# A change to a kernel

A Trainium2 kernel in Tile. Each change is traced through the code before it is run; then its result is given, and at the end why.

## The inputs

From the reference program:

~~~python
D_MODEL = 1024
BATCH = 1
SEQ = 1024
DEPTH = 1
CHUNK = 64
QBLK = 128
EPS = 1e-6
NEG = -1e30
SSM_WIDTH = D_MODEL
SSM_GROUP = 16
SSM_GROUPS = SSM_WIDTH // SSM_GROUP
SSM_STATE = 64
DT_MIN = 1e-3
DT_MAX = 1e-1
N_HEADS = 8
HEAD_DIM = 128
N_KV_HEADS = 2
Q_PER_KV = N_HEADS // N_KV_HEADS
ATT_WIDTH = N_HEADS * HEAD_DIM
KV_WIDTH = N_KV_HEADS * HEAD_DIM
IDX_HEADS = 16
IDX_DIM = 64
TOPK_MAX = 256
ROPE_THETA = 500000.0
ATT_ROT = HEAD_DIM // 4
IDX_ROT = IDX_DIM // 4
FFN_HIDDEN = -(-8 * D_MODEL // (3 * 256)) * 256
SPLIT_SIZES = (SSM_WIDTH, ATT_WIDTH, KV_WIDTH, KV_WIDTH, IDX_HEADS * IDX_DIM, IDX_DIM, IDX_HEADS, D_MODEL, D_MODEL)
IN_WIDTH = SSM_WIDTH + ATT_WIDTH + 2 * KV_WIDTH + IDX_HEADS * IDX_DIM + IDX_DIM + IDX_HEADS + 2 * D_MODEL
kernel_name = 'hybrid_s5_dsa_gated_block'
_drawn_inputs = setup_inputs
def setup_inputs(seed: int = 0) -> dict:
    key = jax.random.key(seed)
    ks = jax.random.split(key, 19)
    f32 = jnp.float32
    G, P, C = SSM_GROUPS, SSM_STATE, SSM_GROUP
    def nrm(k, shape, scale):
        return jax.random.normal(k, shape, f32) * scale
    x = nrm(ks[0], (BATCH, SEQ, D_MODEL), 1.0)
    norm1_g = 1.0 + nrm(ks[1], (DEPTH, D_MODEL), 0.02)
    w_in = nrm(ks[2], (DEPTH, D_MODEL, IN_WIDTH), D_MODEL ** -0.5)
    a_re = -0.5 * jnp.exp(nrm(ks[3], (DEPTH, G, P), 0.02))
    a_im = math.pi * jnp.arange(P, dtype=f32) + nrm(ks[4], (DEPTH, G, P), 0.02)
    log_dt = jax.random.uniform(ks[5], (DEPTH, G), f32, math.log(DT_MIN), math.log(DT_MAX))
    b_re = nrm(ks[6], (DEPTH, G, P, C), (2 * C) ** -0.5)
    b_im = nrm(ks[7], (DEPTH, G, P, C), (2 * C) ** -0.5)
    c_re = nrm(ks[8], (DEPTH, G, C, P), P ** -0.5)
    c_im = nrm(ks[9], (DEPTH, G, C, P), P ** -0.5)
    d_skip = nrm(ks[10], (DEPTH, G, C), 1.0)
    w_glu = nrm(ks[11], (DEPTH, SSM_WIDTH, SSM_WIDTH), SSM_WIDTH ** -0.5)
    w_branch_a = nrm(ks[12], (DEPTH, SSM_WIDTH, D_MODEL), SSM_WIDTH ** -0.5)
    w_branch_b = nrm(ks[13], (DEPTH, ATT_WIDTH, D_MODEL), ATT_WIDTH ** -0.5)
    w_out = nrm(ks[14], (DEPTH, D_MODEL, D_MODEL), D_MODEL ** -0.5)
    norm2_g = 1.0 + nrm(ks[15], (DEPTH, D_MODEL), 0.02)
    w_ffn_in = nrm(ks[16], (DEPTH, D_MODEL, 2 * FFN_HIDDEN), D_MODEL ** -0.5)
    w_ffn_out = nrm(ks[17], (DEPTH, FFN_HIDDEN, D_MODEL), FFN_HIDDEN ** -0.5)
    norm_f_g = 1.0 + nrm(ks[18], (D_MODEL,), 0.02)
    return {'x': x, 'norm1_g': norm1_g, 'w_in': w_in, 'a_re': a_re, 'a_im': a_im, 'log_dt': log_dt,
            'b_re': b_re, 'b_im': b_im, 'c_re': c_re, 'c_im': c_im, 'd_skip': d_skip, 'w_glu': w_glu,
            'w_branch_a': w_branch_a, 'w_branch_b': w_branch_b, 'w_out': w_out, 'norm2_g': norm2_g,
            'w_ffn_in': w_ffn_in, 'w_ffn_out': w_ffn_out, 'norm_f_g': norm_f_g}
def setup_inputs(seed=0):
    import zlib
    import numpy as np
    out = dict(_drawn_inputs(seed))
    spreads = {}
    factors = {'norm1_g': 5.656,
     'a_re': 8.0,
     'a_im': 2.877,
     'log_dt': 2.972,
     'b_re': 4.045,
     'b_im': 4.095,
     'c_re': 4.086,
     'c_im': 4.062,
     'norm2_g': 3.934,
     'norm_f_g': 2.908}
    for name, (base, spread) in spreads.items():
        noise = np.random.default_rng([zlib.crc32(name.encode()), seed]).standard_normal(out[name].shape)
        drawn = base * np.exp(spread * noise) if base else spread * noise
        out[name] = __import__('jax').numpy.asarray(drawn.astype(out[name].dtype))
    for name, factor in factors.items():
        out[name] = (out[name] * factor).astype(out[name].dtype)
    return out
~~~

## The kernel

This version passes the check below. Parts that the changes do not touch are left out, as marked.

~~~python
import math
from contextlib import ExitStack
import concourse.bass as bass
import concourse.tile as tile
from concourse import mybir
from concourse._compat import with_exitstack
F32 = mybir.dt.float32
F32R = mybir.dt.float32r
I32 = mybir.dt.int32
BF16 = mybir.dt.bfloat16
AF = mybir.ActivationFunctionType
OP = mybir.AluOpType
AX = mybir.AxisListType
PSUM = bass.MemoryType.PSUM
P = 128
D = 1024
L = 1024
KT = 8
EPS = 1e-6
NEG = -1e30
TOPK = 256
LIM = -4.9999996974480125e+29
FFN = 2816
FT = FFN // P
T_KI, T_V, T_U, T_Q, T_QI, T_GA, T_GB, T_GLU, T_BRA, T_BRB, T_OUT, T_FFN = (
    0, 3, 5, 13, 21, 29, 37, 45, 53, 61, 69, 77)
C2A, C2B = 0.0019352436065673828, 6.357301884918343e-08
I2PH, I2PL = 0.15911865234375, 3.629074853961356e-05
DBG = {}
@with_exitstack
def block_kernel(ctx, tc, xT, gv, wk, wfo, rope, s5s, s5b, s5c, ldt, dsk, cst, cm, out):
    nc = tc.nc
    V, S, G, PE, SP = nc.vector, nc.scalar, nc.gpsimd, nc.tensor, nc.sync
    def dbg(name, ap):
        if name in DBG:
            SP.dma_start(out=DBG[name], in_=ap)
    const = ctx.enter_context(tc.tile_pool(name="const", bufs=1))
    dram = ctx.enter_context(tc.tile_pool(name="dram", bufs=1, space=bass.MemoryType.DRAM))
    wp = ctx.enter_context(tc.tile_pool(name="wp", bufs=2))
    pg = ctx.enter_context(tc.tile_pool(name="pg", bufs=4, space=PSUM))
    px = ctx.enter_context(tc.tile_pool(name="px", bufs=4, space=PSUM))
    ident = const.tile([P, P], F32, name="ident")
    S.dma_start(out=ident, in_=cst[0])
    gvt = const.tile([P, 3, KT], F32, name="gvt")
    S.dma_start(out=gvt, in_=gv)
    ones = const.tile([P, 1], F32, name="ones")
    V.memset(ones, 1.0)
    def dm(eng, out, in_):
        eng.dma_start(out=out.bitcast(F32), in_=in_.bitcast(F32))
    def r32(ap):
        return ap.bitcast(F32)
    def load_w(t, kt=KT, src=None):
        raw = wp.tile([P, KT, P], F32, tag="raw", name="raw")
        SP.dma_start(out=raw[:, :kt], in_=wk[t] if src is None else src)
        hi = wp.tile([P, KT, P], F32R, tag="whi", name="whi")
        lo = wp.tile([P, KT, P], F32R, tag="wlo", name="wlo")
        S.copy(hi[:, :kt], raw[:, :kt])
        V.tensor_tensor(lo[:, :kt], raw[:, :kt], r32(hi[:, :kt]), op=OP.subtract)
        return hi, lo
    def rstd_bcast(pool, ss, dst, cols):
        n = (cols.stop - cols.start) // P
        sm = px.tile([P, 512], F32, tag="x", name="ssm")
        for j in range(n):
            PE.matmul(sm[:, j:j + 1], ss[:, cols.start + j * P:cols.start + (j + 1) * P], ones,
                      start=True, stop=True)
        v = pool.tile([P, 8], F32, tag="rs_v", name="rs_v")
        r = pool.tile([P, 8], F32, tag="rs_r", name="rs_r")
        t = pool.tile([P, 8], F32, tag="rs_t", name="rs_t")
        v, r, t = v[:, :n], r[:, :n], t[:, :n]
        V.tensor_scalar(v, sm[:, :n], 1.0 / D, EPS, op0=OP.mult, op1=OP.add)
        S.activation(t, v, AF.Sqrt)
        V.reciprocal(r, t)
        V.tensor_tensor(t, r, r, op=OP.mult)
# ... lines 74 to 84 stand in the diff
    for i in range(2, 8):
        off.append(off[-1] + P * (i + 1))
    mp = tc.alloc_tile_pool(name="mp", bufs=1)
    sc = mp.tile([P, off[-1]], F32, name="sc")
    seg = lambda i: sc[:, off[i - 2]:off[i - 1]]
# ... lines 90 to 103 stand in the diff
            ws = []
            for k in range(KT):
                x = xp.tile([P, L], F32, tag="x", name="x", bufs=4)
                (SP if k % 2 == 0 else S).dma_start(out=x, in_=xT[k * P:(k + 1) * P])
                if k < len(first_w):
                    ws.append(load_w(first_w[k]))
                xg = xp.tile([P, L], F32, tag="xg", name="xg", bufs=2)
                V.tensor_scalar(xg, x, gvt[:, 0, k:k + 1], None, op0=OP.mult)
                S.copy(h_hi[:, k], xg)
                V.tensor_tensor(h_lo[:, k], xg, r32(h_hi[:, k]), op=OP.subtract)
                if k == 0:
                    G.tensor_tensor(ss, x, x, op=OP.mult)
# ... lines 116 to 123 stand in the diff
    qscr = dram.tile([KT, P, 8, 2, P], F32R, name="qscr")
# ... lines 125 to 132 stand in the diff
    wq = ip.tile([P, 6, 16], F32, name="wq")
    def split(hi, lo, src):
        S.copy(hi, src)
        V.tensor_tensor(lo, src, r32(hi), op=OP.subtract)
    def split_rb(hi, lo, ps, c):
        t = ep.tile([P, 512], F32, tag="et", name="et")[:, :c.stop - c.start]
        V.tensor_tensor(t, ps, rb[:, c], op=OP.mult)
# ... lines 140 to 150 stand in the diff
                PE.matmul(ps, hi[:, k], act[1][:, k, c], start=False, stop=False)
                PE.matmul(ps, lo[:, k], act[0][:, k, c], start=False, stop=(k == KT - 1))
            evac(c, ps)
    H = (h_hi, h_lo)
    def hilo(width=L):
        hi = ep.tile([P, L], F32R, tag="eh", name="eh")
        lo = ep.tile([P, L], F32R, tag="el", name="el")
        return hi[:, :width], lo[:, :width]
    def table(tag, k, c):
        t = rp.tile([P, 512], F32, tag=tag, name=tag)[:, :c.stop - c.start]
        S.dma_start(out=t, in_=rope[k, :, c])
        return t
    def job_ki(ws):
        ra = rp.tile([P, L], F32, tag="t3", name="ra")
        def evac(c, ps):
            c0, s0 = table("t0", 0, c), table("t1", 1, c)
            G.tensor_tensor(c0, c0, rb[:, c], op=OP.mult)
            G.tensor_tensor(s0, s0, rb[:, c], op=OP.mult)
            xs = rp.tile([P, 512], F32, tag="t4", name="xs")
            V.tensor_tensor(ra[:, c], ps, c0, op=OP.mult)
            for q in range(4):
                o = q ^ 1
                S.copy(xs[32 * q:32 * q + 32], ps[32 * o:32 * o + 32])
            V.tensor_tensor(xs, xs, s0, op=OP.mult)
            V.tensor_tensor(ra[:, c], ra[:, c], xs, op=OP.add)
        gemm(ws, H, evac)
        dbg("t0", ra)
        hi, lo = hilo()
        split(hi, lo, ra)
        for part, t, kk in ((0, hi, ki1), (1, lo, ki2)):
            dm(SP, kk[0:64], t[64:128])
            dm(SP, kk[64:128], t[64:128])
# ... lines 183 to 189 stand in the diff
            t = split_rb(hi[:, c], lo[:, c], ps, c)
            if j == 0:
# ... lines 192 to 198 stand in the diff
                dm(SP, kscr[part, 1, 32:48], t[112:128])
            else:
                dm(SP, kscr[part, 1, 48:128], t[0:80])
        if j == 0:
            S.activation(wq.rearrange("p i h -> p (i h)"), pw[:, :96], AF.Copy, scale=0.25)
    def rope2(x1, x2, c, s):
        n = x1.shape[1]
        t1 = rp.tile([P, 512], F32, tag="t4", name="t1")[:, :n]
        t2 = rp.tile([P, 512], F32, tag="t5", name="t2")[:, :n]
        V.tensor_tensor(t1, x2, s, op=OP.mult)
        G.tensor_tensor(t2, x1, s, op=OP.mult)
        V.tensor_tensor(x1, x1, c, op=OP.mult)
        V.tensor_tensor(x1, x1, t1, op=OP.subtract)
        G.tensor_tensor(x2, x2, c, op=OP.mult)
        V.tensor_tensor(x2, x2, t2, op=OP.add)
    QC = [slice(256, 640), slice(640, 1024)]
    def heads_job(base, b1, b2, tab, chunks, w, t0, put):
        def jobs(b):
            xt = rp.tile([P, L], F32, tag=("t2" if b == b1 else "t3"), name="xt")[:, :w]
            gemm(load_w(base + b), H, lambda c, ps: V.tensor_tensor(xt[:, c.start - t0:c.stop - t0], ps, rb[:, c], op=OP.mult), chunks)
            state[b] = xt
            if b == b2:
                for c in chunks:
                    o = slice(c.start - t0, c.stop - t0)
                    rope2(state[b1][:, o], state[b2][:, o], table("t0", tab, c), table("t1", tab + 1, c))
                for bb in (b1, b2):
                    hi, lo = hilo(w)
                    split(hi, lo, state[bb])
                    put(bb, hi, lo)
        def plain(b):
            hi, lo = hilo(w)
            gemm(load_w(base + b), H,
                 lambda c, ps: split_rb(hi[:, c.start - t0:c.stop - t0], lo[:, c.start - t0:c.stop - t0], ps, c), chunks)
# ... lines 232 to 235 left out
    def put_qi(b, hi, lo):
        for part, t in ((0, hi), (1, lo)):
            dm(SP, qiscr[part, 8 * b:8 * b + 8].rearrange("d h t -> (d h) t"), t)
    def put_q(b, hi, lo):
        for part, t in ((0, hi), (1, lo)):
            dm(SP, qscr[:, 16 * b:16 * b + 16, :, part, :].rearrange("i d h t -> (d h) i t"),
               t.rearrange("p (i t) -> p i t", i=8))
    def job_u(b):
        o = ep.tile([P, L], F32, tag="eh", name="uo")
        gemm(load_w(T_U + b), H,
             lambda c, ps: S.copy(o.rearrange("p (s c) -> p s c", s=8)[:, :, c.start // 8:c.stop // 8],
                                  ps.rearrange("p (c s) -> p s c", s=8)))
        ov = o.rearrange("p (s c) -> p s c", s=8)
        G.tensor_tensor(ov, ov, rb.rearrange("p (c s) -> p s c", s=8), op=OP.mult)
        SP.dma_start(out=uscr[b].rearrange("s r c -> r s c"), in_=o.rearrange("p (s c) -> p s c", s=8))
# ... lines 251 to 257 stand in the diff
        gemm(load_w(T_V + d), H, lambda c, ps: V.tensor_tensor(o[:, c], ps, rb[:, c], op=OP.mult))
        hi, lo = hilo()
        for c in range(2):
            pv = px.tile([P, 512], F32, tag="x", name="pv")
            for j in range(4):
                PE.transpose(pv[:, j * P:(j + 1) * P], o[:, (4 * c + j) * P:(4 * c + j + 1) * P], ident)
            split(hi[:, c * 512:(c + 1) * 512], lo[:, c * 512:(c + 1) * 512], pv)
        for part, t in ((0, hi), (1, lo)):
            dm(SP, vscr[part, :, :, d * P:(d + 1) * P].rearrange("k p d -> p k d"),
               t.rearrange("p (k d) -> p k d", k=8))
    def pieces(i):
# ... lines 269 to 271 left out
        return [slice(j * w, (j + 1) * w) for j in range(n)]
    def job_idx(h):
        st = ip.tile([P, 768], F32R, tag="st", name="st", bufs=2)
        dm(SP, st, qiscr[:, :, h].rearrange("a d t -> (a d) t"))
        for i in range(2, 8):
            for c in pieces(i):
                n = c.stop - c.start
                ps = px.tile([P, 512], F32, tag="x", name="ips")[:, :n]
                r = ip.tile([P, 512], F32, tag="r", name="r", bufs=3)[:, :n]
                q = st[:, (i - 2) * P:(i - 1) * P]
                PE.matmul(ps, q, ki1[:, c], start=True, stop=False)
                PE.matmul(ps, q, ki2[:, c], start=False, stop=True)
                S.activation(r, ps, AF.Relu, scale=0.125)
                V.scalar_tensor_tensor(seg(i)[:, c], r, wq[:, i - 2, h:h + 1], seg(i)[:, c],
                                       op0=OP.mult, op1=OP.add)
# ... lines 287 to 289 left out
    scp = tc.alloc_tile_pool(name="scp", bufs=1, side="right")
# ... lines 291 to 305 left out
    def s5_consts():
        with tc.tile_pool(name="sct", bufs=1, side="right") as tp:
            n_t = [0]
            def T():
                n_t[0] += 1
                return tp.tile([P, GR], F32, name=f"c{n_t[0]}")
# ... lines 312 to 343 left out
            dt, x, th = T(), T(), T()
# ... lines 345 to 411 left out
            rl, p8, rest = T(), T(), T()
# ... lines 413 to 421 left out
    def s5_half(b, hf, sp, U):
# ... lines 423 to 426 left out
        W = [P, 4, P]
        def T(tag, bufs=1):
            return sp.tile(W, F32, tag=tag, name=tag, bufs=bufs)
# ... lines 430 to 432 left out
        SP.dma_start(out=bb, in_=s5b[:, :, gs])
        SP.dma_start(out=cc, in_=s5c[:, :, gs])
# ... lines 435 to 446 left out
        pt = px.tile(W, F32, tag="x", name="s5t")
        for g in range(4):
            PE.transpose(pt[:, g], bt[:, g].rearrange("p s c -> p (s c)"), ident)
        S.copy(ba, pt)
        pk = px.tile(W, F32, tag="x", name="s5k")
        for g in range(4):
            PE.matmul(pk[:16, g], bt[:, g, 7], ct1[:, g, 0:8], start=True, stop=True)
        kt = sp.tile([16, 4, P], F32, tag="kt", name="kt")
        dd = sp.tile([16, 4, 16], F32, tag="dd", name="dd")
        V.tensor_tensor(dd, dk[:, gs, None].to_broadcast([16, 4, 16]),
                        ident[:16, None, :16].to_broadcast([16, 4, 16]), op=MU)
        S.copy(kt[:, :, 16:], pk[:16, :, 16:])
        V.tensor_tensor(kt[:, :, :16], pk[:16, :, :16], dd, op=AD)
        tp = toep[hf]
        for s_ in range(8):
            SP.dma_start(out=tp[16 * s_:16 * s_ + 16, :, 16 * s_:], in_=kt[:, :, :P - 16 * s_])
        yield
        t1, t2, t3 = T("t1"), T("t2"), T("t3")
        cb = cvec[:, None, :].to_broadcast(W)
        gt(t1, cb, qh[:, gs, None].to_broadcast(W), op=MU)
        gt(t2, cb, ql[:, gs, None].to_broadcast(W), op=MU)
        gt(t3, t1, t2, op=AD)
        V.tensor_scalar(t3, t3, MAGIC, MAGIC, op0=AD, op1=SU)
        gt(t1, t1, t3, op=SU)
        gt(t1, t1, t2, op=AD)
        sn, cs = T("sn"), T("cs")
        V.tensor_scalar(t1, t1, 0.5, -0.5, op0=OP.min, op1=OP.max)
        S.activation(t2, t1, AF.Abs)
        S.activation(sn, t1, AF.Sin, scale=tps)
        S.activation(cs, t2, AF.Sin, scale=-TWO_PI_S, bias=hpi)
        yield
        pa = px.tile(W, F32, tag="x", name="s5a")
        for g in range(4):
            PE.matmul(pa[:, g], ba[:, g], U[:, hf * 4 + g], start=True, stop=True)
        a1, a2 = T("a1", 2), T("a2", 2)
        V.tensor_tensor(a1, pa, cs, op=MU)
        V.tensor_tensor(a2[:64], pa[64:], sn[64:], op=MU)
        V.tensor_tensor(a2[64:], pa[:64], sn[:64], op=MU)
        gt(a1, a1, a2, op=SU)
        for g in range(4):
            V.tensor_tensor_scan(a1[:, g], r8[:, g0 + g:g0 + g + 1].to_broadcast([P, P]), a1[:, g], 0.0,
                                 op0=MU, op1=AD)
        V.tensor_tensor(a2[:64], a1[64:], sn[64:], op=MU)
        V.tensor_tensor(a2[64:], a1[:64], sn[:64], op=MU)
        gt(a1, a1, cs, op=MU)
        gt(a1, a1, a2, op=AD)
        yield
        py = px.tile(W, F32, tag="x", name="s5y")
        for g in range(4):
            PE.matmul(py[:, g], tp[:, g], U[:, hf * 4 + g], start=True, stop=False)
            PE.matmul(py[:, g, 1:], ct1[:, g, 1:9], a1[:, g, :P - 1], start=False, stop=True)
        ys = sp.tile(W, F32, tag="ys", name="ys")
        S.copy(ys, py)
        SP.dma_start(out=yscr[b][:, hf * 4:hf * 4 + 4], in_=ys)
        yield
    def s5_batch(b, sp):
        U = sp.tile([P, 8, P], F32, tag="U", name="U", bufs=1)
        SP.dma_start(out=U, in_=uscr[b].rearrange("s (ci g) c -> (s ci) g c", g=8))
        for hf in range(2):
            yield from s5_half(b, hf, sp, U)
    def topk():
        bits = tk.tile([P, 6], I32, name="bits")
        cand = tk.tile([P, 6], I32, name="cand")
        flip = tk.tile([P, 6], I32, name="flip")
        cnt = tk.tile([P, 6], F32, name="cnt")
        thr = tk.tile([P, 6], F32, name="thr")
        junk = tk.tile([P, L], BF16, name="junk")
        zero = tk.tile([P, 1], F32, name="zero")
        V.memset(zero, 0.0)
        def count(t, op=OP.is_ge):
            for i in range(2, 8):
                n = P * (i + 1)
                V.tensor_scalar(junk[:, :n], seg(i), t[:, i - 2:i - 1], None, op0=op, op1=OP.add,
                                accum_out=cnt[:, i - 2:i - 1])
        V.memset(thr, 0.0)
        count(thr)
        V.tensor_scalar(bits, cnt, TOPK - 0.5, -1.0, op0=OP.is_lt, op1=OP.mult)
        yield
        for k in range(30, -1, -1):
            V.tensor_scalar(cand, bits, 1 << k, None, op0=OP.bitwise_xor)
            count(cand.bitcast(F32))
            V.tensor_scalar(flip, cnt, TOPK - 0.5, float(1 << k), op0=OP.is_ge, op1=OP.mult)
            V.tensor_tensor(bits, bits, flip, op=OP.bitwise_xor)
            yield
        V.tensor_scalar(thr, bits.bitcast(F32), LIM, None, op0=OP.max)
# ... lines 532 to 539 stand in the diff
            V.tensor_scalar(cnt[:, i - 2:i - 1], cnt[:, i - 2:i - 1], -1.0, float(TOPK), op0=OP.mult, op1=OP.add)
            V.scalar_tensor_tensor(eq[:, :n], pre[:, :n], cnt[:, i - 2:i - 1], eq[:, :n],
                                   op0=OP.is_le, op1=OP.mult)
            V.scalar_tensor_tensor(x, x, -1.0, eq[:, :n], op0=OP.add, op1=OP.add)
# ... lines 544 to 551 stand in the diff
            V.tensor_tensor(t[:, c], t[:, c], sg[:, c], op=OP.mult)
# ... lines 553 to 560 stand in the diff
        gt_ = gate_in(0, m)
        def evac(c, ps):
            V.tensor_tensor(gt_[:, c], ps, gt_[:, c], op=OP.mult)
        gemm(load_w(T_BRA + m), ya, evac)
        SP.dma_start(out=mascr[m], in_=gt_)
    def attn(i, g, kk, vv, at, ob):
        nk = P * (i + 1)
        scale = 1.0 / math.sqrt(128.0)
        q = at.tile([P, 4, 2, P], F32R, tag="q", name="q", bufs=2)
        dm(SP, q, qscr[i, :, 4 * g:4 * g + 4])
        mask = cmz[:, P * (1 - i):] if i < 2 else seg(i)
# ... lines 572 to 578 stand in the diff
                PE.matmul(ps, q[:, h, 0], kk[:, 0, g, c], start=True, stop=False)
                PE.matmul(ps, q[:, h, 0], kk[:, 1, g, c], start=False, stop=False)
                PE.matmul(ps, q[:, h, 1], kk[:, 0, g, c], start=False, stop=True)
                V.tensor_tensor_reduce(p[:, c], ps, mask[:, c], scale=scale,
                                       scalar=(-3e38 if n == 0 else mx[:, h, n - 1:n]),
                                       op0=OP.add, op1=OP.max, accum_out=mx[:, h, n:n + 1])
            n = len(pc)
            V.tensor_scalar(mx[:, h, 2:3], mx[:, h, n - 1:n], -1.0, None, op0=OP.mult)
            S.activation(p[:, :nk], p[:, :nk], AF.Exp, bias=mx[:, h, 2:3], accum_out=mx[:, h, 3:4])
            V.reciprocal(mx[:, h, 3:4], mx[:, h, 3:4])
            V.tensor_scalar(p[:, :nk], p[:, :nk], mx[:, h, 3:4], None, op0=OP.mult)
            pr.append(p)
            yield
        po = pg.tile([P, 512], F32, tag="g", name="po")
        for kb in range(i + 1):
            pt = pg.tile([P, 512], F32, tag="g", name="pt")
# ... lines 595 to 601 stand in the diff
            PE.matmul(po, vv[:, 0, kb, d], tl, start=False, stop=False)
# ... lines 603 to 614 stand in the diff
            V.tensor_tensor(gt_[:, c], gt_[:, c], ma[:, c], op=OP.add)
# ... lines 616 to 622 stand in the diff
            add_sq(x2[:, m, c], ss[:, c], m == 0)
        gemm(load_w(T_OUT + m), mg, evac)
    def add_sq(x, ss, first):
# ... lines 626 to 636 stand in the diff
        def evac(c, ps):
            V.tensor_tensor(sl[:, c], sl[:, c], ps, op=OP.mult)
            split(hi[:, c], lo[:, c], sl[:, c])
        gemm(load_w(T_FFN + FT + j), tiles, evac)
        return hi, lo
    def job_fout(m, k0, acts, x2, ss):
        n = len(acts)
        hi, lo = load_w(0, n, wfo[m][:, k0:k0 + n])
        for c in HALVES:
            ps = pg.tile([P, 512], F32, tag="g", name="g")
            for k in range(n):
                PE.matmul(ps, hi[:, k], acts[k][0][:, c], start=(k == 0), stop=False)
                PE.matmul(ps, hi[:, k], acts[k][1][:, c], start=False, stop=False)
                PE.matmul(ps, lo[:, k], acts[k][0][:, c], start=False, stop=(k == n - 1))
            V.tensor_tensor(x2[:, m, c], ps, x2[:, m, c], op=OP.add)
            if ss is not None:
                add_sq(x2[:, m, c], ss[:, c], m == 0)
    def drain(it):
# ... lines 655 to 673 stand in the diff
    def chain(*gs):
        for g in gs:
            yield from g
# ... lines 677 to 733 stand in the diff
    if "ao" in DBG:
        dm(SP, DBG["ao"][0], ob[0])
        dm(SP, DBG["ao"][1], ob[1])
    mgp = tc.alloc_tile_pool(name="mgp", bufs=1, side="right")
    mg = (mgp.tile([P, KT, L], F32R, name="mg_hi"), mgp.tile([P, KT, L], F32R, name="mg_lo"))
# ... lines 739 to 744 stand in the diff
    ss = xp2.tile([P, L], F32, name="ss2")
    rb = xp2.tile([P, L], F32, name="rb2")
    for m in range(8):
        job_out(m, mg, x2, ss)
    mgp.release()
# ... lines 750 to 758 stand in the diff
    k0 = 0
    for n in (6, 6, 5, 5):
        acts = [job_ffn(k0 + j, h2, act) for j in range(n)]
        for m in range(8):
# ... lines 763 to 777 stand in the diff
    f = np.float32
    a = {k: np.asarray(v) for k, v in inputs.items()}
    w = a["w_in"][0]
    C = _COLS
    d_k = lambda h, lo, hi: [C["k"] + h * 128 + d for d in range(lo, hi)]
    ki_order = list(range(8)) + list(range(16, 40)) + list(range(8, 16)) + list(range(40, 64))
    t0 = (d_k(0, 0, 16) + d_k(1, 0, 16) + d_k(0, 16, 32) + d_k(1, 16, 32) + [C["ki"] + d for d in ki_order])
# ... lines 785 to 788 left out
    cols = t0 + t1 + t2 + list(range(C["v"], C["v"] + 256))
    cols += [C["u"] + j for j in perm_u]
    cols += [C["q"] + h * 128 + d for d in range(128) for h in range(8)]
    cols += [C["qi"] + h * 64 + d for d in ki_order for h in range(16)]
    cols += list(range(C["ga"], C["ga"] + 1024)) + list(range(C["gb"], C["gb"] + 1024))
    pu = np.array(perm_u)
    mats = [w[:, cols], a["w_glu"][0][pu][:, pu], a["w_branch_a"][0][pu], a["w_branch_b"][0], a["w_out"][0],
            a["w_ffn_in"][0]]
    big = np.concatenate(mats, axis=1)
    nt = big.shape[1] // 128
    wk = np.ascontiguousarray(big.reshape(8, 128, nt, 128).transpose(2, 1, 0, 3))
    wfo = np.ascontiguousarray(a["w_ffn_out"][0].reshape(22, 128, 8, 128).transpose(2, 1, 0, 3))
    xT = np.ascontiguousarray(a["x"][0].T)
# ... lines 802 to 811 left out
    c0 = np.concatenate([ca, ca, ca, ca, ci, one, ci, one])
# ... lines 813 to 829 left out
    return dict(xT=xT, gv=gv, wk=wk, wfo=wfo, rope=rope, s5s=s5s, s5b=s5b, s5c=s5c, ldt=ldt, dsk=dsk,
                cst=cst, cm=cm)
# ... lines 832 to 844 left out
~~~

## The check

Each version is built for the chip and then run in the instruction-level simulator with its race detector on. The run must end, and the outputs must be finite and agree with the reference within bounds. A version can fail by a data race, a semaphore race, a deadlock, NaN or inf, wrong values, a read of memory that it has not written, or a refusal by the build. The simulator fills memory that was never written with NaN and refuses most reads of bytes that still belong to an earlier tile. Tile gives a tile its slot at its first write; tiles of one tag take their slots in the order in which the code first writes them, while other ready work may be reordered; a deadlock over slots is found when the kernel is built.

## Change 1, to the kernel above

~~~diff
--- before.py
+++ after.py
@@ -74,11 +74,13 @@
         V.tensor_tensor(t, t, v, op=OP.mult)
         V.tensor_scalar(t, t, -0.5, 1.5, op0=OP.mult, op1=OP.add)
         V.tensor_tensor(r, r, t, op=OP.mult)
-        bc = px.tile([P, 512], F32, tag="x", name="bc")
-        for j in range(n):
-            PE.matmul(bc[:, j * P:(j + 1) * P], r[:, j:j + 1].to_broadcast([P, P]), ident,
-                      start=True, stop=True)
-        S.copy(dst[:, cols], bc[:, :n * P])
+        for j0 in range(0, n, 4):
+            w = min(4, n - j0)
+            bc = px.tile([P, 512], F32, tag="x", name="bc")
+            for j in range(w):
+                PE.matmul(bc[:, j * P:(j + 1) * P], r[:, j0 + j:j0 + j + 1].to_broadcast([P, P]), ident,
+                          start=True, stop=True)
+            S.copy(dst[:, cols.start + j0 * P:cols.start + (j0 + w) * P], bc[:, :w * P])
     H0, H1 = slice(0, 512), slice(512, 1024)
     HALVES = [H0, H1]
     off = [0]
@@ -90,14 +92,11 @@
     cmz = mp.tile([P, 256], F32, name="cmz")
     V.memset(cmz[:, :P], 0.0)
     S.dma_start(out=cmz[:, P:], in_=cm)
-    G.memset(sc, 0.0)
-    for i in range(2, 8):
-        G.tensor_tensor(seg(i)[:, i * P:], seg(i)[:, i * P:], cmz[:, P:], op=OP.add)
     tk = tc.alloc_tile_pool(name="tk", bufs=1)
     hp = tc.alloc_tile_pool(name="hp", bufs=1)
     h_hi = hp.tile([P, KT, L], F32R, name="h_hi")
     h_lo = hp.tile([P, KT, L], F32R, name="h_lo")
-    rb = hp.tile([P, L], F32, name="rb")
+    rb = mp.tile([P, L], F32, name="rb")
     def head(first_w):
         with tc.tile_pool(name="xp", bufs=1, side="right") as xp:
             ss = xp.tile([P, L], F32, name="ss")
@@ -116,8 +115,7 @@
                 else:
                     S.activation(x, x, AF.Square)
                     G.tensor_tensor(ss, ss, x, op=OP.add)
-            for c in HALVES:
-                rstd_bcast(xp, ss, rb, c)
+            rstd_bcast(xp, ss, rb, slice(0, L))
         return ws
     kscr = dram.tile([2, 2, P, L], F32R, name="kscr")
     vscr = dram.tile([2, KT, P, 256], F32R, name="vscr")
@@ -125,8 +123,10 @@
     qiscr = dram.tile([2, 64, 16, 768], F32R, name="qiscr")
     gscr = dram.tile([2, KT, P, L], F32, name="gscr")
     mascr = dram.tile([KT, P, L], F32, name="mascr")
+    oscr = dram.tile([2, P, 8, 5 * P], F32R, name="oscr")
     uscr = [dram.tile([8, P, P], F32, name=f"uscr{b}") for b in range(8)]
     yscr = [dram.tile([P, 8, P], F32, name=f"yscr{b}") for b in range(8)]
+    ep = tc.alloc_tile_pool(name="ep", bufs=2, side="right")
     ip = tc.alloc_tile_pool(name="ip", bufs=1, side="right")
     ki1 = ip.tile([P, L], F32R, name="ki1")
     ki2 = ip.tile([P, L], F32R, name="ki2")
@@ -140,11 +140,11 @@
         S.copy(hi, t)
         G.tensor_tensor(lo, t, r32(hi), op=OP.subtract)
         return t
-    def gemm(ws, act, evac, chunks=HALVES):
+    def gemm(ws, act, evac, chunks=HALVES, pool=None):
         hi, lo = ws
         for c in chunks:
             n = c.stop - c.start
-            full = pg.tile([P, 512], F32, tag="g", name="g")
+            full = px.tile([P, 512], F32, tag="x", name="gx") if pool else pg.tile([P, 512], F32, tag="g", name="g")
             ps = full[:, :n]
             for k in range(KT):
                 PE.matmul(ps, hi[:, k], act[0][:, k, c], start=(k == 0), stop=False)
@@ -183,7 +183,7 @@
             for q in range(2):
                 for h in range(2):
                     dm(SP, kscr[part, h, 16 * q:16 * q + 16], t[32 * q + 16 * h:32 * q + 16 * h + 16])
-    def job_kn(j, ws):
+    def job_kn(j, ws, pool=None):
         hi, lo = hilo()
         pw = px.tile([P, 512], F32, tag="x", name="pw") if j == 0 else None
         def evac(c, ps):
@@ -192,7 +192,7 @@
                 for i in range(max(2, c.start // P), c.stop // P):
                     PE.transpose(pw[:, (i - 2) * 16:(i - 1) * 16], t[:16, i * P - c.start:(i + 1) * P - c.start],
                                  ident[:16, :16])
-        gemm(ws, H, evac)
+        gemm(ws, H, evac, pool=pool)
         for part, t in ((0, hi), (1, lo)):
             if j == 0:
                 dm(SP, kscr[part, 0, 32:128], t[16:112])
@@ -251,7 +251,6 @@
     def job_gate(w, m):
         o = ep.tile([P, L], F32, tag="eh", name="go")
         gemm(load_w((T_GA, T_GB)[w] + m), H, lambda c, ps: S.copy(o[:, c], ps))
-        G.tensor_tensor(o, o, rb, op=OP.mult)
         SP.dma_start(out=gscr[w, m], in_=o)
     def job_v(d):
         o = ep.tile([P, L], F32, tag="eh", name="vo")
@@ -532,8 +531,8 @@
         for i in range(2, 8):
             n = P * (i + 1)
             x, t = seg(i), thr[:, i - 2:i - 1]
-            eq = cp.tile([P, L], F32, tag="c0", name="eq")
-            pre = cp.tile([P, L], F32, tag="c1", name="pre")
+            eq = ep.tile([P, L], F32, tag="eh", name="eq")
+            pre = ep.tile([P, L], F32, tag="el", name="pre")
             V.tensor_scalar(eq[:, :n], x, t, None, op0=OP.is_equal)
             V.tensor_tensor_scan(pre[:, :n], eq[:, :n], zero.to_broadcast([P, n]), 0.0, op0=OP.add, op1=OP.add)
             V.tensor_scalar(x, x, t, None, op0=OP.is_gt, op1=OP.add, accum_out=cnt[:, i - 2:i - 1])
@@ -544,8 +543,8 @@
             V.tensor_scalar(x, x, -NEG, None, op0=OP.mult)
             yield
     def job_glu(m, ya):
-        t = cp.tile([P, L], F32, tag="c0", name="yt")
-        sg = cp.tile([P, L], F32, tag="c1", name="sg")
+        t = ep.tile([P, L], F32, tag="eh", name="yt")
+        sg = ep.tile([P, L], F32, tag="el", name="sg")
         def evac(c, ps):
             S.activation(sg[:, c], ps, AF.Sigmoid)
             V.tensor_tensor(t[:, c], r32(y_hi[:, m, c]), r32(y_lo[:, m, c]), op=OP.add)
@@ -553,8 +552,9 @@
             split(ya[0][:, m, c], ya[1][:, m, c], t[:, c])
         gemm(load_w(T_GLU + m), (y_hi, y_lo), evac)
     def gate_in(w, m):
-        t = cp.tile([P, L], F32, tag="c0", name="gate")
+        t = ep.tile([P, L], F32, tag="eh", name="gate")
         SP.dma_start(out=t, in_=gscr[w, m])
+        G.tensor_tensor(t, t, rb, op=OP.mult)
         S.activation(t, t, AF.Sigmoid)
         return t
     def job_bra(m, ya):
@@ -572,7 +572,7 @@
         mx = at.tile([P, 4, 4], F32, tag="mx", name="mx", bufs=2)
         pr = []
         for h in range(4):
-            p = at.tile([P, L], F32, tag="p", name="p", bufs=8)
+            p = at.tile([P, L], F32, tag="p", name="p", bufs=6)
             pc = pieces(i)
             for n, c in enumerate(pc):
                 ps = px.tile([P, 512], F32, tag="x", name="sps")[:, :c.stop - c.start]
@@ -595,7 +595,7 @@
             for h in range(4):
                 PE.transpose(pt[:, h * P:(h + 1) * P], pr[h][:, kb * P:(kb + 1) * P], ident)
             th = at.tile([P, 512], F32R, tag="th", name="th", bufs=2)
-            tl = at.tile([P, 512], F32R, tag="tl", name="tl", bufs=2)
+            tl = at.tile([P, 512], F32R, tag="tl", name="tl", bufs=1)
             split(th, tl, pt)
             d = slice(g * P, (g + 1) * P)
             PE.matmul(po, vv[:, 0, kb, d], th, start=(kb == 0), stop=False)
@@ -603,12 +603,19 @@
             PE.matmul(po, vv[:, 1, kb, d], th, start=False, stop=(kb == i))
             if kb % 2:
                 yield
-        split(ob[0][:, 4 * g:4 * g + 4, i * P:(i + 1) * P], ob[1][:, 4 * g:4 * g + 4, i * P:(i + 1) * P],
-              po.rearrange("p (h t) -> p h t", h=4))
+        ov = po.rearrange("p (h t) -> p h t", h=4)
+        if ob is None:
+            sh = at.tile([P, 4, P], F32R, tag="sh", name="sh")
+            sl = at.tile([P, 4, P], F32R, tag="sl", name="sl")
+            split(sh, sl, ov)
+            for part, t in ((0, sh), (1, sl)):
+                dm(SP, oscr[part, :, 4 * g:4 * g + 4, (i - 3) * P:(i - 2) * P], t)
+        else:
+            split(ob[0][:, 4 * g:4 * g + 4, i * P:(i + 1) * P], ob[1][:, 4 * g:4 * g + 4, i * P:(i + 1) * P], ov)
         yield
     def job_brb(m, ob, mg):
         gt_ = gate_in(1, m)
-        ma = cp.tile([P, L], F32, tag="c1", name="ma")
+        ma = ep.tile([P, L], F32, tag="el", name="ma")
         SP.dma_start(out=ma, in_=mascr[m])
         def evac(c, ps):
             V.tensor_tensor(gt_[:, c], ps, gt_[:, c], op=OP.mult)
@@ -616,7 +623,7 @@
             split(mg[0][:, m, c], mg[1][:, m, c], gt_[:, c])
         gemm(load_w(T_BRB + m), ob, evac)
     def job_out(m, mg, x2, ss):
-        xt = cp.tile([P, L], F32, tag="c0", name="xt")
+        xt = ep.tile([P, L], F32, tag="eh", name="xt")
         SP.dma_start(out=xt, in_=xT[m * P:(m + 1) * P])
         def evac(c, ps):
             V.tensor_tensor(x2[:, m, c], ps, xt[:, c], op=OP.add)
@@ -626,11 +633,11 @@
         if first:
             S.activation(ss, x, AF.Square)
         else:
-            sq = cp.tile([P, 512], F32, tag="sq", name="sq")
+            sq = ep.tile([P, 512], F32, tag="et", name="sq")
             S.activation(sq, x, AF.Square)
             V.tensor_tensor(ss, ss, sq, op=OP.add)
     def job_ffn(j, tiles, act):
-        sl = cp.tile([P, L], F32, tag="c0", name="sl")
+        sl = ep.tile([P, L], F32, tag="eh", name="sl")
         gemm(load_w(T_FFN + j), tiles, lambda c, ps: S.activation(sl[:, c], ps, AF.Silu))
         hi = act.tile([P, L], F32R, tag="ah", name="ah")
         lo = act.tile([P, L], F32R, tag="al", name="al")
@@ -655,19 +662,18 @@
         for _ in it:
             pass
     s5_consts()
-    ep = tc.alloc_tile_pool(name="ep", bufs=2, side="right")
-    w0, w1 = head([T_KI, T_KI + 1])
-    s5_consts()
+    w0, w1, w2 = head([T_KI, T_KI + 1, T_KI + 2])
     rp = tc.alloc_tile_pool(name="rp", bufs=1, side="right")
     job_ki(w0)
     job_kn(0, w1)
-    job_kn(1, load_w(T_KI + 2))
+    job_kn(1, w2, px)
     job_u(0)
     qi = heads_job(T_QI, 0, 4, 4, QC, 768, 256, put_qi)
     qq = heads_job(T_Q, 0, 1, 2, HALVES, L, 0, put_q)
     for j in qi[:2] + qq[:2]:
         j()
     rp.release()
+    s5_consts()
     sp = tc.alloc_tile_pool(name="sp", bufs=1, side="right")
     main = qi[2:] + [lambda b=b: job_u(b) for b in range(1, 8)] + [lambda d=d: job_v(d) for d in range(2)] + qq[2:]
     main += [lambda w=w, m=m: job_gate(w, m) for w in range(2) for m in range(8)]
@@ -677,57 +683,74 @@
     s5 = chain(*[s5_batch(b, sp) for b in range(8)])
     idx = chain(*[job_idx(h) for h in range(16)])
     tkg = topk()
+    G.memset(sc, 0.0)
+    for i in range(2, 8):
+        G.tensor_tensor(seg(i)[:, i * P:], seg(i)[:, i * P:], cmz[:, P:], op=OP.add)
+    def gelu_in():
+        for b in range(8):
+            yl = ep.tile([P, 8, P], F32, tag="eh", name="yl")
+            yg = ep.tile([P, P, 8], F32, tag="el", name="yg")
+            SP.dma_start(out=yl, in_=yscr[b].rearrange("(s co) g c -> (co g) s c", s=8))
+            S.activation(yg.rearrange("p c s -> p s c"), yl, AF.Gelu_apprx_tanh)
+            split(y_hi[:, b], y_lo[:, b], yg.rearrange("p c s -> p (c s)"))
+            yield
+    yp = None
     for j, f in enumerate(main):
         f()
         if j >= 2:
             next(s5, None)
             next(s5, None)
+            if j % 3:
+                next(s5, None)
         if j >= 6:
             next(idx, None)
             next(idx, None)
         if j >= 22:
             next(tkg, None)
-    drain(s5)
-    drain(idx)
-    dbg("sc", sc)
-    sp.release()
-    ep.release()
-    scp.release()
-    ip.release()
-    cp = tc.alloc_tile_pool(name="cp", bufs=2, side="right")
-    yp = tc.alloc_tile_pool(name="yp", bufs=1, side="right")
-    y_hi = yp.tile([P, KT, L], F32R, name="y_hi")
-    y_lo = yp.tile([P, KT, L], F32R, name="y_lo")
-    for b in range(8):
-        yl = cp.tile([P, 8, P], F32, tag="c0", name="yl")
-        yg = cp.tile([P, P, 8], F32, tag="c1", name="yg")
-        SP.dma_start(out=yl, in_=yscr[b].rearrange("(s co) g c -> (co g) s c", s=8))
-        S.activation(yg.rearrange("p c s -> p s c"), yl, AF.Gelu_apprx_tanh)
-        ygf = yg.rearrange("p c s -> p (c s)")
-        split(y_hi[:, b], y_lo[:, b], ygf)
+        if j == 28:
+            drain(s5)
+            drain(idx)
+            sp.release()
+            scp.release()
+            ip.release()
+            yp = tc.alloc_tile_pool(name="yp", bufs=1, side="right")
+            y_hi = yp.tile([P, KT, L], F32R, name="y_hi")
+            y_lo = yp.tile([P, KT, L], F32R, name="y_lo")
+            gel = gelu_in()
+        if j > 28:
+            next(gel, None)
+    drain(gel)
     hp.release()
     yap = tc.alloc_tile_pool(name="yap", bufs=1)
     ya = (yap.tile([P, KT, L], F32R, name="ya_hi"), yap.tile([P, KT, L], F32R, name="ya_lo"))
     for m in range(8):
         job_glu(m, ya)
         next(tkg, None)
-    yp.release()
-    for m in range(8):
-        job_bra(m, ya)
+        next(tkg, None)
         next(tkg, None)
     drain(tkg)
-    dbg("mask", sc)
-    yap.release()
-    tk.release()
-    op_ = tc.alloc_tile_pool(name="op", bufs=1)
-    ob = (op_.tile([P, 8, L], F32R, name="o_hi"), op_.tile([P, 8, L], F32R, name="o_lo"))
+    yp.release()
     at = tc.alloc_tile_pool(name="at", bufs=1, side="right")
     kk = at.tile([P, 2, 2, L], F32R, name="kk")
     vv = at.tile([P, 2, KT, 256], F32R, name="vv")
     for part in range(2):
         dm(SP, kk[:, part], kscr[part].rearrange("h d t -> d h t"))
         dm(SP, vv[:, part], vscr[part].rearrange("k p d -> p k d"))
-    for i in range(8):
+    spilled = (7, 6, 5, 4, 3)
+    early = chain(*[attn(i, g, kk, vv, at, None) for i in spilled for g in range(2)])
+    for m in range(8):
+        job_bra(m, ya)
+        for _ in range(10):
+            next(early, None)
+    drain(early)
+    yap.release()
+    op_ = tc.alloc_tile_pool(name="op", bufs=1)
+    ob = (op_.tile([P, 8, L], F32R, name="o_hi"), op_.tile([P, 8, L], F32R, name="o_lo"))
+    i0 = min(spilled)
+    for part in range(2):
+        for h in range(0, 8, 4):
+            dm(SP, ob[part][:, h:h + 4, i0 * P:], oscr[part, :, h:h + 4])
+    for i in (2, 1, 0):
         for g in range(2):
             drain(attn(i, g, kk, vv, at, ob))
     at.release()
@@ -739,6 +762,7 @@
     for m in range(8):
         job_brb(m, ob, mg)
     op_.release()
+    tk.release()
     mp.release()
     xp2 = tc.alloc_tile_pool(name="xp2", bufs=1)
     x2 = xp2.tile([P, KT, L], F32, name="x2")
@@ -750,9 +774,9 @@
     h2p = tc.alloc_tile_pool(name="h2p", bufs=1)
     h2 = (h2p.tile([P, KT, L], F32R, name="h2_hi"), h2p.tile([P, KT, L], F32R, name="h2_lo"))
     for c in HALVES:
-        rstd_bcast(cp, ss, rb, c)
+        rstd_bcast(ep, ss, rb, c)
         for k in range(KT):
-            t = cp.tile([P, 512], F32, tag="sq", name="nt")
+            t = ep.tile([P, 512], F32, tag="et", name="nt")
             V.scalar_tensor_tensor(t, x2[:, k, c], gvt[:, 1, k:k + 1], rb[:, c], op0=OP.mult, op1=OP.mult)
             split(h2[0][:, k, c], h2[1][:, k, c], t)
     act = tc.alloc_tile_pool(name="act", bufs=7, side="right")
@@ -763,15 +787,15 @@
             job_fout(m, k0, acts, x2, ss if k0 + n == FT else None)
         k0 += n
     for c in HALVES:
-        rstd_bcast(cp, ss, rb, c)
+        rstd_bcast(ep, ss, rb, c)
         for k in range(KT):
-            t = cp.tile([P, 512], F32, tag="sq", name="nt")
+            t = ep.tile([P, 512], F32, tag="et", name="nt")
             V.scalar_tensor_tensor(t, x2[:, k, c], gvt[:, 2, k:k + 1], rb[:, c], op0=OP.mult, op1=OP.mult)
             SP.dma_start(out=out[k * P:(k + 1) * P, c], in_=t)
     act.release()
     h2p.release()
     xp2.release()
-    cp.release()
+    ep.release()
 _COLS = {"u": 0, "q": 1024, "k": 2048, "v": 2304, "qi": 2560, "ki": 3584, "wi": 3648, "ga": 3664, "gb": 4688}
 def lay_out(inputs):
     import numpy as np
~~~

### Trace

1. The diff in order.
- `rstd_bcast`: broadcast looped in groups of four columns, one `px` "x" bank each.
- `sc` memset and causal add moved from the top to after `tkg = topk()`.
- `rb` moves from `hp` to `mp`.
- `head`: one `rstd_bcast` call with `slice(0, L)`.
- New DRAM `oscr` [2,128,8,640]; `ep` allocated earlier, on the right, before `ip`.
- `gemm`/`job_kn`: optional `px` bank.
- `job_gate` drops the `rb` multiply; `gate_in` gains it.
- Tags `c0/c1/sq` of `cp` become `eh/el/et` of `ep`.
- `attn`: "p" bufs 8 to 6, "tl" 2 to 1, spill path when `ob is None`.
- Driver: three weights from `head`, `s5_consts` moved, third S5 step, early pool release at j == 28, `gelu_in`, early attention, reload of `ob`, `tk` released later, `cp` gone.

2. `rstd_bcast` with n = 8. `sm[:, j:j + 1]` writes columns 0..7 of one bank, each `start=True, stop=True`. The Trainium skill's PSUM page says `first_mm` clears bits, not data, so earlier columns survive. `v`, `r`, `t` are [P, 8] and `[:, :8]` fits. j0 = 0 gives w = 4 and destination columns 0..511; j0 = 4 gives 512..1023. With c = H1, n = 4: j0 = 0, destination 512..1023. Indices close.

3. `head([T_KI, T_KI + 1, T_KI + 2])`: `load_w` uses tags "raw", "whi", "wlo" in `wp` with `bufs=2`. Three loads precede any gemm in code order. Trip k = 0 takes slot 0, k = 1 slot 1, k = 2 needs slot 0 of "whi". Its earlier holder, w0, is released only after `job_ki(w0)`, which is written later. Does the third load stall something `job_ki` needs? The load's writes of "whi" and "wlo" are `S.copy(hi...)` on ScalarE and `V.tensor_tensor(lo...)` on VectorE. The skill states ScalarE and VectorE queues are strict FIFO. After k = 2 come `S.copy(h_hi[:, 2], xg)` through `h_hi[:, 7]`, which `job_ki`'s matmuls read over all k. If issue followed code order strictly, that would be a cycle: w2 waits for w0's last matmul, which waits for `h_hi[:, 7]`, queued behind w2's copy.

4. The same question under Tile's scheduler. It uses a priority heap and takes a slot at first write; other ready work may be reordered ahead of a write that has no slot. The `h_hi` copies for k = 2..7 depend only on x and `xg`, not on w2, so they can be scheduled while w2's copy is pending. "raw" for w2 takes slot 0 once w0's copies have read it. Within "whi", w2 follows w0 and w1 in order, so tag order is kept. `job_ki`'s gemm needs `pg`, H, w0, then `rb` from `head`: none needs w2. w0 then frees at the end of `job_ki`'s gemm, w2 loads, `job_kn(0, w1)` and `job_kn(1, w2, px)` follow. No tag has a later tile that must precede: the next user of "raw" after w2 is `job_u(0)`, written after. x with bufs=4 and xg with bufs=2 are freed by `h_hi`, `h_lo` and `ss` work alone. The pool `xp` closes on release of those tiles, none held by w2. No cycle remains.

5. Right-side stack. Order now: `s5_consts` pool needs `scp`, printed as `scp = tc.alloc_tile_pool(... side="right")` after `ip`. Right: ep, ip, scp. `head` opens xp above and closes it; `rp` opens and is released; `s5_consts` opens sct and closes; then sp. At j == 28: `sp.release()`, `scp.release()`, `ip.release()` is last-in first-out above ep. yp sits on ep; at replaces yp; mgp then act follow; ep last. Left: mp, tk, hp; hp out, yap in; yap out, op in; op, tk, mp out; then xp2, h2p. Stack order holds.

6. `s5_consts()` is called twice in the new text: the hunk's context line `s5_consts()` after `drain` is printed without a minus, followed by `-    ep = ...`, `w0, w1 = head`, `-    s5_consts()`. The before text thus has two calls, one before `head` and one after; the new one has one before and one after `rp.release()`. Both fill tiles of `scp` through `sct`, and the names made by `T()` recur in a fresh pool. A doubled call was in the passing code, and a rewrite before any reader in `s5_batch` gives the same values. `ep` was formerly allocated between; now it precedes both.

7. `sc` and `rb`. `mp` lives until after `job_brb`, so `rb` stays alive for `gate_in(0, m)` and `gate_in(1, m)`. `rb = xp2.tile(... "rb2")` rebinds the enclosing variable. `gate_in` is closed over `rb`, but every call traces before that rebinding. First reads of `rb` come after `head`. `seg(i)` is first read by the causal add right after the memset at driver start, then by `job_idx` at j ≥ 6. Writers precede readers.

8. j == 28 drain. `main` is qi[2:] (6), u (7), v (2), qq[2:] (6 if qq has 8), gates 16: 37. `qi` users: 6, so all 21 qi/u/v/qq jobs end at j = 20. s5 batch b = 0 begins at j = 2; steps per batch: 2 halves × 4 yields = 8. Steps through job j: j = 2 gives 3, j = 3 gives 2, j = 4 and 5 give 3 each. Batch b needs uscr[b], written by `job_u(b)` at main index 5 + b. Batch 1's U load traces at step 9: j = 2..5 total 11, so step 9 falls at j = 5, before `job_u(1)` at index 6. Then `SP.dma_start(out=U, in_=uscr[1]...)` would read DRAM never written.

9. Step 8 depends on the order within unprinted lines after `main +=`; two context lines between the hunks at 673 and 677 are `def chain`, so `main` is otherwise fully shown up to the omitted 672..673 region.10. Correction to step 9: the hunk prints both `main` lines, after `def drain`'s tail, and the next printed lines are `def chain`, so no line of `main` is hidden between. `qi` has one job per block of T_QI (21 to 29, eight blocks), so `qi[2:]` occupies j = 0..5 and `job_u(1)` j = 6. In the old text j = 2..5 took 2 × 4 = 8 steps, so batch 1 opened at the ninth step, j = 6, just after `job_u(1)`. Now eleven steps fall before it. The omitted part of `s5_half` could hold further yields: with five per half, batch 1 opens at step 11, still at j = 5; six per half would move it to j = 6. The printed four put it at step 9. Tile orders accesses as traced, so a load traced before the store to `uscr[1]` gets no wait for it; the store waits for the load.

11. Space in early attention, in bytes: const 640, mp 22016, tk about 2240, ep 20480, wp 24576, yap 65536, at 16384 + 16384 + 24576 + 8192 + 128 + 4096 + 2048 + 4096 = 75904. Total 211392, under about 208 KiB, the skill's usable SBUF figure. It fits.

12. Spill: i = 7..3 maps to columns (i − 3)·128, 0..639; the reload fills `ob` from 384 to 1023, and i = 2, 1, 0 fill the rest. "p" with six slots holds four live heads. `early` is fully drained before the reload. `gelu_in` takes eight steps at j = 29..36. These close.

13. Forecast: the fault met first is the U load of batch 1, traced at j = 5 from DRAM `uscr[1]` that only `job_u(1)` at j = 6 writes. It holds on every schedule, unless omitted yields lengthen each half to six. A read of unwritten memory is expected.

Verdict before the run: it reads memory that it has not written, or goes out of bounds (chance of passing: 10 in 100).

### Result

The version produced NaN or inf.

~~~text
NonfiniteError: uscr1_99 has 131072 nan elements, 100%
~~~

## Trying a fix

Steps 8 to 10 already found this fault. The message's uscr1 is the DRAM tile uscr[1]; its 131072 elements are 8 × 128 × 128, so 100% NaN means that nothing of job_u(1) had arrived. The third next(s5, None) must not run before j = 6.

~~~diff
--- before.py
+++ after.py
@@ -701,5 +701,5 @@
             next(s5, None)
             next(s5, None)
-            if j % 3:
+            if j > 5 and j % 3:
                 next(s5, None)
         if j >= 6:
~~~

Through j = 5 the generator again takes eight steps, as in the passing kernel, so batch 1 opens at j = 6 after job_u(1). From there at most eight steps fall in three jobs, and a batch has at least eight, so batches 2 to 7 trail their job_u. Pools and space stay unchanged. The remaining risk is a fault in the later spill or early release that the NaN hid; step 12 argues against it. Chance of passing: 85 in 100.

The patched version passed the check.

The run confirms that the early load was the fault and that nothing later in the change failed behind it; the patched version was not run on a chip. The patch cures the fault. It gives up three extra S5 steps, at j = 2, 4 and 5, and keeps the third step from j = 7 on. Opening at j = 6 exactly assumes no further yield in the left-out lines of `s5_half`; extra ones would only open the batches later. `job_u(1)` at main[6] assumes eight jobs in `qi`.

## Why change 1 failed

The deciding rule comes from the order of the trace: a load waits only for stores to its DRAM tile that are traced before it, so `job_u(b)` must be called before the step that opens batch b. Two steps per job kept that order before the change, by count alone, with the ninth step at j = 6, just after `job_u(1)`.

A chip would be harmed too: U would take old DRAM bytes and the S5 output would be wrong (not run).

The trace in hindsight. The forecast named the right load; the check reported it as NaN in `uscr[1]`. Steps 8 and 10 decided it, and the recount agrees. Step 9's "depends on the order within unprinted lines" is false: both `main` lines are printed, as step 10 says. The 211392 bytes of step 11 add up, though they leave out the small `rs_v`, `rs_r` and `rs_t` tiles that `rstd_bcast(ep, ss, rb, c)` later puts in `ep`, which would still fit. Steps 8 and 10 rest on eight jobs in `qi` and on no further yields in the left-out parts of `s5_half`; the message fits both. Step 3's doubt about w2 is settled as step 4 has it: a slot deadlock is found at the build, and the patched version, with the same three loads in `head`, passed. The trace named no second fault, and the passing run showed none.

To carry over. When a change alters the pace of a generator interleaved with a job list, or the order of the jobs, count at which job index each DRAM load is traced and compare it with the index of the job that stores that buffer.
